# A change to a kernel

A Trainium2 kernel in raw Bass. Each change is traced through the code before it is run; then its result is given, and at the end why.

## The inputs

From the reference program:

~~~python
D_MODEL = 1024
BATCH = 1
SEQ = 128
DEPTH = 2
DEC_BATCH = 1
DEC_SEQ = 512
PAST_LEN = 128
GRID_W = 64
N_MOD = 9
D_FF = 2816
H_MLA = 8
QK_NOPE = 64
ROPE_DIM = 32
V_HD = 64
Q_LORA = 256
KV_LORA = 128
D_MLA = H_MLA * V_HD
MLA_SCALE = (QK_NOPE + ROPE_DIM) ** -0.5
H_RWKV = 4
RWKV_HD = 64
D_RWKV = H_RWKV * RWKV_HD
LORA_WA = 64
LORA_G = 128
RWKV_COLS = 3 * D_RWKV + 4 * LORA_WA + LORA_G
DECAY_SCALE = 0.6065306597126334
RWKV_GN_EPS = 64e-5
H_RET = 4
RET_DK = 64
RET_DV = 64
D_RET = H_RET * RET_DV
RET_CHUNK = 128
RET_COLS = 2 * H_RET * RET_DK + 3 * D_RET
RET_GN_EPS = 1e-5
D_MIX = D_MLA + D_RWKV + D_RET
IN_COLS = Q_LORA + KV_LORA + ROPE_DIM + RWKV_COLS + RET_COLS
ROPE_BASE = 10000.0
Q_BLOCK = 128
NORM_EPS = 1e-6
kernel_name = 'hybrid_mla_rwkv7_retention_prefix_dit_step'
_drawn_inputs = setup_inputs
def setup_inputs(seed: int = 0) -> dict:
    key = jax.random.key(seed)
    keys = jax.random.split(key, 40)
    counter = [0]
    def nk():
        kk = keys[counter[0]]
        counter[0] += 1
        return kk
    def nrm(shape, s=1.0):
        return s * jax.random.normal(nk(), shape, jnp.float32)
    def gain(shape):
        return 1.0 + nrm(shape, 0.05)
    rwkv_off = jnp.array([0.0, 0.0, 0.0, 0.0, 0.85, 1.0, 0.0, 1.0], jnp.float32)[None, :, None]
    rwkv_sc = jnp.array([0.5, 0.5, 0.5, 0.5, 0.05, 0.05, 0.1, 0.05], jnp.float32)[None, :, None]
    return {
        'x_prompt': nrm((BATCH, SEQ, D_MODEL)),
        'x_sample': nrm((DEC_BATCH, DEC_SEQ, D_MODEL)),
        'cache_mla_ckv': nrm((DEC_BATCH, DEPTH, PAST_LEN, KV_LORA)),
        'cache_mla_krope': nrm((DEC_BATCH, DEPTH, PAST_LEN, ROPE_DIM)),
        'state_rwkv': nrm((DEC_BATCH, DEPTH, 2, H_RWKV, RWKV_HD, RWKV_HD), 0.5),
        'state_ret': nrm((DEC_BATCH, DEPTH, 2, H_RET, RET_DK, RET_DV), 0.5),
        'c': nrm((DEC_BATCH, D_MODEL)),
        'c_ctx': nrm((D_MODEL,)),
        'norm_g': gain((DEPTH, 6, D_MODEL)),
        'w_mod': nrm((DEPTH, D_MODEL, N_MOD * D_MODEL), D_MODEL ** -0.5),
        'b_mod': nrm((DEPTH, N_MOD * D_MODEL), 0.02),
        'ffn_wi': nrm((DEPTH, 2, D_MODEL, 2 * D_FF), D_MODEL ** -0.5),
        'ffn_wo': nrm((DEPTH, 2, D_FF, D_MODEL), D_FF ** -0.5),
        'w_in': nrm((DEPTH, D_MODEL, IN_COLS), D_MODEL ** -0.5),
        'w_out': nrm((DEPTH, D_MIX, D_MODEL), D_MIX ** -0.5),
        'mla_norm_q': gain((DEPTH, Q_LORA)),
        'mla_norm_kv': gain((DEPTH, KV_LORA)),
        'mla_wq_up': nrm((DEPTH, Q_LORA, H_MLA * (QK_NOPE + ROPE_DIM)), Q_LORA ** -0.5),
        'mla_wkv_up': nrm((DEPTH, KV_LORA, H_MLA * (QK_NOPE + V_HD)), KV_LORA ** -0.5),
        'rwkv_mu': jax.random.uniform(nk(), (DEPTH, RWKV_COLS), jnp.float32),
        'rwkv_vec': rwkv_off + rwkv_sc * nrm((DEPTH, 8, D_RWKV)),
        'rwkv_lora_up': nrm((DEPTH, 4, LORA_WA, D_RWKV), 0.5 * LORA_WA ** -0.5),
        'rwkv_g_up': nrm((DEPTH, LORA_G, D_RWKV), LORA_G ** -0.5),
        'ret_gn': gain((DEPTH, 2, D_RET)),
    }
def setup_inputs(seed=0):
    import zlib
    import numpy as np
    out = dict(_drawn_inputs(seed))
    spreads = {}
    factors = {'cache_mla_ckv': 2.959, 'cache_mla_krope': 5.228, 'state_rwkv': 12.058, 'mla_norm_q': 8.0}
    for name, (base, spread) in spreads.items():
        noise = np.random.default_rng([zlib.crc32(name.encode()), seed]).standard_normal(out[name].shape)
        drawn = base * np.exp(spread * noise) if base else spread * noise
        out[name] = __import__('jax').numpy.asarray(drawn.astype(out[name].dtype))
    for name, factor in factors.items():
        out[name] = (out[name] * factor).astype(out[name].dtype)
    return out
~~~

## The kernel

This version passes the check below. Parts that the changes do not touch are left out, as marked.

~~~python
from contextlib import ExitStack
import numpy as np
import concourse.bass as bass
from concourse import mybir
F32 = mybir.dt.float32
F32R = mybir.dt.float32r
ALU = mybir.AluOpType
ACT = mybir.ActivationFunctionType
AX = mybir.AxisListType.X
P = 128
D = 1024
KD = D // P
DEPTH = 2
LAT, CTX, PAST = 512, 128, 128
TOK = LAT + CTX
NT = TOK // P
NL = LAT // P
D_FF = 2816
NF = D_FF // P
H_MLA, NOPE, ROPE, VHD = 8, 64, 32, 64
# ... lines 21 to 30 left out
SUBS = ("ffn", "mix", "ffn")
# ... lines 32 to 52 left out
LOW_SLOT = {"ffn": (10, 11, 13), "mix": (7, 8, 8)}
CUT_SLOT = {"ffn": (12, 14), "mix": (6, 7)}
GATE_SLOT = {"ffn": (5, 6, 7, 8), "mix": (4, 4, 5, 5)}
# ... lines 56 to 68 stand in the diff
def wa_bank(c, d):
    return 6 + d if c == 0 else (5 + 2 * d) ^ flip(c - 1)
def side_bank(c, b):
# ... lines 72 to 83 left out
        self.at, self.end = start, start + size
# ... lines 85 to 89 left out
def build(nc, i, o):
    ctx = ExitStack()
    with ctx:
        base = (nc.sbuf_base + 127) // 128 * 128
        whole = Fixed(base, nc.sbuf_usable_end - base)
        def place(name, shape, at, dt=F32):
# ... lines 96 to 133 left out
        part_hi = [place(f"part_hi{s}", [P, HK, P], r_hi + at, F32R) for s, at in enumerate(part_at)]
        part_lo = [place(f"part_lo{s}", [P, HK, P], r_lo + at, F32R) for s, at in enumerate(part_at)]
# ... lines 136 to 141 left out
        sum3_lo = [place(f"sum3_lo{k}", [P, 2, HT], at, F32R)
                   for k, at in enumerate((at_gates + s_words, r_wor + 4 * s_words))]
        sums = [place(f"sums{b}", [P, HK, HT], r_act + 4 * 5 * D + b * s_words) for b in range(2)]
        f_p1, f_p5, f_u2, f_s2 = (place(name, [P, HT], at_sg + 4 * HT * n)
                                  for n, name in enumerate(("f_p1", "f_p5", "f_u2", "f_s2")))
# ... lines 147 to 165 left out
        wm0 = [place(f"wm0_{n}", [P, KD, MOD_UNIT * P], at) for n, at in enumerate(
            [r_big, r_big + 16384, r_act + 36864, r_mod])]
        PS = ctx.enter_context(nc.psum_tensor("PS", [P, 8, 512], F32))
# ... lines 169 to 309 left out
        sml = keep("sml", [P, 40])
# ... lines 311 to 332 left out
        Pm = keep("Pm", [P, 2, TOK], rb)
# ... lines 334 to 338 left out
        mx = keep("mx", [P, 40], rb)
        nb = keep("nb", [P, 40], rb)
        rsum = keep("rsum", [P, 40], rb)
# ... lines 342 to 390 left out
        kk = keep("kk", [P, 2, RWW], rb)
# ... lines 392 to 403 left out
        X = [keep(f"X{d}", [P, NH, P], rq) for d in range(2)]
# ... lines 405 to 432 left out
        GN = ((yc, sqg, gst), (yc2, sqg2, gst2))
        S = {}
        def stage(name, per):
            S[name] = Stage(ctx.enter_context(nc.semaphore(name)), per)
        def series(name, per, *names):
            s_ = ctx.enter_context(nc.semaphore(name))
            for turn, one in enumerate(names):
                S[one] = Stage(s_, per, turn, len(names))
        stage("mix_columns", 16)
        stage("mla_tables", 16 * 6)
        stage("mla_weights", 16)
        stage("ret_tables", 16 * 10)
        stage("lora_tables", 16 * 6)
        stage("rwkv_tables", 16 * 2)
        stage("finish_tables", 16 * 2)
        stage("rwkv_states", 16 * 2)
        stage("mix_stored", 16 * 4)
        for name, per in (("rs_q", 3), ("kr", 3), ("kr_all", 1), ("kr_rest", 3), ("q_mm", 8), ("q_top", 8),
                          ("q_rope", 24), ("k_mm", 4), ("k_even", 4), ("k_odd", 4), ("v_mm", 6),
                          ("v_out", 6), ("s_mm", 40), ("p_exp", 40), ("pv", 40)):
            stage(name, per)
        series("probs_turned", 40, "p_T5", "p_T")
        series("probs_turned_out", 40, "pt5", "pt")
        series("squares_gained", 1, "sq_qkv", "q_gained")
        series("mean_squares", 1, "ms_q", "ms_kv")
        series("kv_latent", 1, "rc_kv", "ckv")
        series("kv_sums", 1, "ss_qkv", "rt_kv")
        series("cached_kv", 1, "co_T", "co")
        series("row_maxima", 40, "s_max", "s_bias")
        series("attended", 5, "r_inv", "o_out")
        for name, per in (("rot_mm", 4), ("rot_sin", 4), ("rot_cos", 4), ("roped", 4), ("kt_T", 5), ("kt_out", 5),
                          ("v_decayed", 5), ("kv_mm", 5), ("kv_out", 5), ("ret_chain", 12), ("rs_mm", 5), ("rs_masked", 5),
                          ("q_decayed", 4), ("ro_mm", 5), ("ret_in", 2)):
            stage(name, per)
        for name, per in (("gn_sq", 10), ("gn_scaled", 10), ("g_silu", 1), ("g_gain", 5)):
            stage(name, per)
        series("gated", 5, "g_mul", "ret_o")
        series("gn_statistics", 10, "gn_sum", "gn_mean", "gn_centred")
        stage("gn_ss", 10)
        series("gn_rstd", 10, "gn_ms", "gn_rs")
        for name, per in (("mix_constants", 5), ("nbr_sum", 9), ("own_part", 9), ("shifted", 9), ("kk_inv", 4), ("lora_act", 2)):
            stage(name, per)
        series("chunk_tensor", 5, "wa_mm", "cs_mm", "tok_T")
        series("chunk_scalar", 5, "w_tanh", "a_tanh", "decays", "p_inv", "alpha_tok", "kappa_tok")
        series("chunk_vector", 5, "w_bias", "w_sig", "a_sig", "pc", "alpha", "rho", "b_a", "beta", "rk", "beta_tok", "v_tok",
               "bv")
        series("chunk_gpsimd", 5, "kd_a", "kd", "kd_sum", "kappa")
        series("solve_products", 5, "lb_mm0", "lb_mm1", "lk_mm0", "lk_mm1", "lv_mm0", "lv_mm1")
        series("masked_products", 5, "lm40", "lm41")
        series("chunk_rows_out", 5, "lb0", "lb1", "lko0", "lko1")
# ... lines 483 to 489 stand in the diff
        stage("t10", 30)
        stage("t11", 30)
        series("solve_results", 5, "gh_mm0", "gh_mm1", "fin_mm0", "fin_mm1", "yl_mm0", "yl_mm1")
        series("gh_out", 5, "gh0", "gh1")
        series("yl", 5, "yl_out0", "yl_out1")
        series("n", 5, "n_out0", "n_out1")
        series("mt_rg", 4, "mt_out0", "rg_out0", "mt_out1", "rg_out1")
        for d in range(2):
            for name, per in (("x", 50), ("xt", 10), ("dx_mm", 25)):
                stage(name + str(d), per)
        for name, per in (("gate_mm", 5), ("gate_out", 5), ("cols_T", 6), ("cols_out", 6)):
            stage(name, per)
        series("states", 3, "st_mm", "st_out")
        series("latent_y", 4, "y_mm", "y_sum")
        series("all_columns", 2, "all_T", "all_out")
        series("rwkv_finish", 5, "y_dirs", "y_gain", "y_bonus", "rwkv_o")
        def until(eng, l, name, k):
            if S[name].per * l + k > 0:
                eng.wait_ge(S[name].sem, S[name].value(l, k))
        def PP(bank, at, n):
            return PSF[:, bank * 512 + at:bank * 512 + at + n]
        def mix_tables(sp, l):
# ... lines 512 to 514 left out
            for dst, src in ((cosm[:], i["cosm"]), (sinm[:], i["sinm"]), (wk[:], i["wk"][l]), (wv[:], i["wv"][l]),
                             (ckvT[:, 0:PAST], i["ckvc"][l]), (krT[0:ROPE, 0:PAST], i["krc"][l])):
                sp.dma_start(dst, src).then_inc(S["mla_tables"].sem, 16)
        def mix_sync(sp, l):
# ... lines 519 to 522 left out
            for dst, src in ((permT[:], i["permT"]), (dmask[:], i["dmask"]), (xi[:], i["xi"]), (zeta[:], i["zeta"]),
                             (gch[:], i["gch"]), (rgn[:], i["rgn"][l]),
                             (Rall[:, 0, 0, :, :], i["st_ret"][l][:, 0]), (Rall[:, NL - 1, 1, :, :], i["st_ret"][l][:, 1])):
                sp.dma_start(dst, src).then_inc(S["ret_tables"].sem, 16)
            until(sp, l, "q_rope", 24)
            until(sp, l, "co", 1)
            for dst, src in ((cosr[:], i["cosr"]), (sinr[:], i["sinr"])):
                sp.dma_start(dst, src).then_inc(S["ret_tables"].sem, 16)
# ... lines 531 to 536 left out
            for dst, src in ((v01[:], i["v01"][l]), (upw[:], i["upw"][l]), (upa[:], i["upa"][l]), (hsel[:], i["hsel"]),
                             (tri[:], i["tri"]), (lvl[:], i["lvl"])):
                sp.dma_start(dst, src).then_inc(S["lora_tables"].sem, 16)
            until(sp, l, "ret_o", 5)
            for dst, src in ((id64[:], i["id64"]), (mask2[:], i["mask2"])):
                sp.dma_start(dst, src).then_inc(S["rwkv_tables"].sem, 16)
            until(sp, l, "o_out", 5)
            until(sp, l, "mix_stored", 48)
            for dst, src in ((STa[:, 0, 0, :, :], i["st_rwkv"][l][:, 0]),
                             (STa[:, NL - 1, 1, :, :], i["st_rwkv"][l][:, 1])):
                sp.dma_start(dst, src).then_inc(S["rwkv_states"].sem, 16)
            until(sp, l, "wa_mm", 5)
            until(sp, l, "w_bias", 5)
            for dst, src in ((gup[:], i["gup"][l]), (v7[:], i["v7"][l])):
                sp.dma_start(dst, src).then_inc(S["finish_tables"].sem, 16)
# ... lines 552 to 555 left out
        def split(bank, rows=P):
            return ((0, 384, PSF[0:rows, bank * 512 + P:bank * 512 + 512]),
                    (384, TOK, PSF[0:rows, bank * 512 + 512:bank * 512 + 768]))
        def mix_squares(pe, l):
            until(pe, l, "sq_qkv", 1)
            pe.wait_ge(s_me, MOD_FIRST + 1 + MOD_STAGES.index(3 * l + 1))
# ... lines 562 to 568 left out
        def mix_tensor(pe, l):
            n = 3 * l + 1
            def keys(hp, b):
                for c in range(2):
                    mm = pe.matmul(PP(b, P, 384) if c == 0 else PP(b + 1, 0, 384), wk[:, hp * P:(hp + 1) * P],
# ... lines 574 to 605 left out
            vals(4, 2)
            until(pe, l, "v_out", 2)
            vals(5, 3)
# ... lines 609 to 615 stand in the diff
                else:
                    until(pe, l, "v_out", 6)
                    query_out(1)
# ... lines 619 to 627 left out
                    for a, z, dst in split(b):
                        mm = pe.matmul(dst, q, KT[0:96, h, a:z], start=True, stop=True)
                else:
# ... lines 631 to 637 stand in the diff
                    pe.transpose(PP(2 * (x_ % 2), 0, P), Pm[:, x_ % 2, 4 * P:5 * P], ident[:]).then_inc(S["p_T5"].sem, 1)
                for kt in range(4 if t < NL else 1):
# ... lines 640 to 649 stand in the diff
                        at = slice(half * 64, (half + 1) * 64)
                        mm = pe.matmul(PS[at, 5, h * VHD:(h + 1) * VHD],
                                       PT[:, x_ % 2, kt * P + half * 64:kt * P + (half + 1) * 64],
                                       V[:, kt if t < NL else 5, h * VHD:(h + 1) * VHD], start=(kt == 0),
                                       stop=(kt == nk - 1))
                mm.then_inc(S["pv"].sem, 1)
# ... lines 656 to 673 left out
            def kv(t):
# ... lines 675 to 678 left out
                for h in range(NH):
                    ft, pr = divmod(h, 2)
# ... lines 681 to 684 left out
            def ret_scores(t):
# ... lines 686 to 689 left out
                for h in range(NH):
                    ft, pr = divmod(h, 2)
                    r = slice(pr * HD, (pr + 1) * HD)
# ... lines 693 to 695 left out
            def ret_out(t):
# ... lines 697 to 700 left out
                def dst(d, h):
                    ft, pr = divmod(h, 2)
                    return PS[:, 6 + pr, (2 * d + ft) * HD:(2 * d + ft + 1) * HD]
                for d in range(2):
                    for h in range(NH):
                        for at in (slice(0, 64), slice(64, P)):
                            mm = pe.matmul(dst(d, h)[at], Sm[:, h, d, at], retv[:, t, h * HD:(h + 1) * HD],
                                           start=(d == 0 and h < 2), stop=(t == NL and d == 1 and h >= 2))
                if t < NL:
                    for d in range(2):
                        for h in range(NH):
                            ft, pr = divmod(h, 2)
                            r = slice(pr * HD, (pr + 1) * HD)
# ... lines 714 to 716 left out
            def beside(x_):
# ... lines 718 to 720 left out
                if x_ == 5:
                    query_out(7)
                    pe.transpose(PS[:, 6, 0:P], ckvT[:, PAST + LAT:PAST + TOK], ident[:])
                    pe.transpose(PS[:, 6, P:P + ROPE], mz[0:ROPE, 3, LAT:TOK], ident[0:ROPE, 0:ROPE])\
# ... lines 725 to 731 left out
                if 0 <= x_ - OUT_STEP < 2 * NT:
                    t, part = divmod(x_ - OUT_STEP, 2)
                    if part == 0:
                        ret_scores(t)
                    else:
                        ret_out(t)
                if x_ == 30:
# ... lines 739 to 749 stand in the diff
            for x_ in range(40):
                if x_ < 5:
                    if x_ in (1, 3):
# ... lines 753 to 764 left out
        def first_half_out(a_, l, q):
            n, j = 3 * l + 1, q % 2
            a_.wait_ge(s_in, u0(n) + q + 1)
            src = PP(3 * j, P, TOK)
            if q < 2 or q in (6, 7):
                dst = {0: mz[:, 0, :], 1: mz[:, 2, :], 6: rqk[:, 0, :], 7: rqk[:, 2, :]}[q]
                a_.activation(dst, src, ACT.Copy).then_inc(s_ea, 1)
            elif q < 8:
                f = {2: RW_R, 3: RW_K, 4: RW_V, 5: RW_ZW}[q]
                a_.activation(rwz[:, f, 1:1 + LAT], src[:, 0:LAT], ACT.Copy)
                a_.activation(rwz[:, f, 2 + LAT:2 + TOK], src[:, LAT:TOK], ACT.Copy).then_inc(s_ea, 1)
            elif q == 8:
                a_.activation(rwz[:, RW_ZG, 1:1 + 384], src[:, 0:384], ACT.Copy).then_inc(s_ea, 1)
# ... lines 778 to 783 left out
        def mix_scalar_ahead(a_, l, q):
# ... lines 785 to 790 left out
            if q == 7:
                until(a_, l, "sq_qkv", 1)
                for k in range(2):
                    m = a_.activation(mz[:, k, :], mz[:, k, :], ACT.Copy, scale=mcol[:, C_GQ + k:C_GQ + k + 1])
# ... lines 795 to 802 left out
        def mix_scalar(a_, l, first_cuts):
# ... lines 804 to 819 left out
            top(0, 6)
            top(1, 0)
            vals(4)
# ... lines 823 to 837 stand in the diff
                    until(a_, l, "p_T5", x_ + 1)
                    a_.activation(PT[:, x_ % 2, 512:TOK], PP(2 * (x_ % 2), 0, P), ACT.Copy).then_inc(S["pt5"].sem, 1)
                until(a_, l, "p_T", x_ + 1)
                w = 512 if t < NL else P
                a_.activation(PT[:, x_ % 2, 0:w], PS[:, 4, 0:w], ACT.Copy).then_inc(S["pt"].sem, 1 if t < NL else 2)
            def beside(x_):
# ... lines 844 to 855 left out
                t, part = divmod(x_ - OUT_STEP - 2, 2)
                if part == 0 and 0 <= t < NT:
# ... lines 858 to 860 left out
                if x_ == 27:
                    lora_tanh(a_, l, RW_ZG)
                if x_ == 29:
# ... lines 864 to 871 stand in the diff
                if x_ < 5:
                    top(x_ + 3, 6)
                pt(x_)
# ... lines 875 to 891 left out
        def gn_square(a_, l, x_):
# ... lines 893 to 895 left out
            yc_, sqg_, _ = GN[x_ // NT]
            a_.activation(sqg_[:, x_ % 2, :], yc_[:, x_ % 2, :], ACT.Square).then_inc(S["gn_sq"].sem, 1)
        def second_half_out(v_, l, q):
# ... lines 899 to 908 left out
            elif q < 8:
                f = {2: RW_R + 1, 3: RW_K + 1, 4: RW_V + 1, 5: RW_ZA}[q]
                v_.tensor_copy(rwz[:, f, 1:1 + GA[1]], hi_)
                v_.tensor_copy(rwz[:, f, 1 + GA[1]:1 + LAT], lo_[:, 0:P])
                v_.tensor_copy(rwz[:, f, 2 + LAT:2 + TOK], lo_[:, P:2 * P]).then_inc(s_eb, 1)
            elif q == 8:
                v_.tensor_copy(rwz[:, RW_ZG, 1 + 384:1 + LAT], PS[:, 3 * j + 1, 0:P])
                v_.tensor_copy(rwz[:, RW_ZG, 2 + LAT:2 + TOK], PS[:, 3 * j + 1, P:2 * P]).then_inc(s_eb, 1)
            else:
                dst = retv if q == 11 else gts[:, :, (q - 9) * 256:(q - 8) * 256]
                v_.tensor_copy(dst[:, 2:5, :], PP(3 * j + 1, 0, 768).rearrange("p (t n) -> p t n", t=3)).then_inc(s_eb, 1)
        def gn_stats(v_, l, x_, src):
            yc_, _, gst_ = GN[x_ // NT]
            sl = x_ % 2
            v_.reduce_sum(gst_[:, sl, 0, :].rearrange("p (q r) -> p q r", r=2), src, AX).then_inc(S["gn_sum"].sem, 1)
# ... lines 924 to 926 left out
            v_.tensor_tensor(yc_[:, sl, :].rearrange("p (q r v) -> p q r v", r=2, v=HD), src,
# ... lines 928 to 930 left out
        def gn_squares(v_, l, x_):
            _, sqg_, gst_ = GN[x_ // NT]
            until(v_, l, "gn_sq", x_ + 1)
            v_.reduce_sum(gst_[:, x_ % 2, 2, :], sqg_[:, x_ % 2, :].rearrange("p (g v) -> p g v", v=HD), AX)\
                .then_inc(S["gn_ss"].sem, 1)
        def gn_scale(v_, l, x_):
            yc_, _, gst_ = GN[x_ // NT]
# ... lines 938 to 941 left out
        def mix_vector_ahead(v_, l, q):
            n = 3 * l + 1
            mm_ = lambda name, k: until(v_, l, name, k)
            if q == 8:
                mod_write(v_, MOD_STAGES.index(n), *MOD_SHARES[n])
            if q == 9:
                mm_("ss_qkv", 1)
                v_.tensor_scalar(sml[:, 0:NT], PS[:, 6, 0:NT], 1.0 / QL, NORM_EPS, ALU.mult, ALU.add)\
                    .then_inc(S["ms_q"].sem, 1)
                v_.tensor_scalar(rtmp[:], PP(6, P, TOK), 1.0 / KVL, NORM_EPS, ALU.mult, ALU.add).then_inc(S["ms_kv"].sem, 1)
# ... lines 952 to 962 left out
        def mix_vector(v_, l, first_cuts):
# ... lines 964 to 986 left out
            v_.tensor_copy(KT[64:96, 0:2, :], krT[0:32, :].unsqueeze(1).broadcast_to([32, 2, PAST + TOK]))\
                .then_inc(S["kr_all"].sem, 1)
            q_rope(0, 6)
# ... lines 990 to 1005 stand in the diff
                    .then_inc(S["o_out"].sem, 1)
            def rope_sin(f):
# ... lines 1008 to 1010 left out
                v_.tensor_tensor(rot[:, f % 2, :], PP(6, P, TOK), sinr[:], ALU.mult).then_inc(S["rot_sin"].sem, 1)
# ... lines 1012 to 1043 left out
            def beside(x_):
# ... lines 1045 to 1057 left out
                t, part = divmod(x_ - OUT_STEP, 2)
                if part == 0 and 0 <= t < NT:
                    masked(t)
                if part == 0 and 0 < t <= NT:
                    gn_squares(v_, l, t - 1)
                if part == 1 and 0 <= t < NT:
# ... lines 1064 to 1066 left out
                    gn_stats(v_, l, t, PS[:, 6:8, 0:256].rearrange("p r (q v) -> p q r v", v=HD))
                if part == 1 and 0 < t < NT:
                    finish(t - 1)
# ... lines 1070 to 1089 stand in the diff
            row_max(1)
# ... lines 1091 to 1102 stand in the diff
            until(po, l, "gn_ss", x_ + 1)
            po.tensor_scalar(gst_[:, x_ % 2, 2, :], gst_[:, x_ % 2, 2, :], 1.0 / HD, eps, ALU.mult, ALU.add)\
                .then_inc(S["gn_ms"].sem, 1)
            until(po, l, "gn_ms", x_ + 1)
            po.tensor_tensor(gst_[:, x_ % 2, 3, :], gst_[:, x_ % 2, 2, :], powe[:], ALU.pow).then_inc(S["gn_rs"].sem, 1)
        def mix_gpsimd(po, l):
            until(po, l, "ms_q", 1)
            po.tensor_tensor(sml[:, 8:8 + NT], sml[:, 0:NT], powe[:, 0:NT], ALU.pow).then_inc(S["rs_q"].sem, 1)
            until(po, l, "rs_q", 1)
            po.tensor_scalar(sml[:, 16:16 + NT], sml[:, 8:8 + NT], MLA_SCALE, None, ALU.mult).then_inc(S["rs_q"].sem, 2)
# ... lines 1113 to 1156 left out
        def rows(h):
            return slice((h % 2) * HD, (h % 2 + 1) * HD)
        def shift_scalar(a_, l, f):
            until(a_, l, "mix_constants", 5)
            until(a_, l, "nbr_sum", f + 1)
            a_.activation(rwz[:, f, 1:RWW - 1], rwz[:, f, 1:RWW - 1], ACT.Copy, scale=mcon[:, 0, f:f + 1])\
# ... lines 1163 to 1175 left out
        def shift_gpsimd(po, l):
# ... lines 1177 to 1181 left out
            po.tensor_scalar(sml[:, 32:34], mcol[:, C_V5:C_V5 + 2], -1.0, 1.0, ALU.mult, ALU.add)\
# ... lines 1183 to 1186 left out
            po.memset(rwz[:, :, 1 + LAT:2 + LAT], 0.0)
            po.memset(rwz[:, :, RWW - 2:RWW], 0.0).then_inc(S["mix_constants"].sem, 1)
        def key_sums(pe, l):
            until(pe, l, "kk_sq", 1)
            until(pe, l, "lora_tables", 96)
            until(pe, l, "gn_centred", 5)
            for t in range(NT):
                for ft in range(2):
# ... lines 1195 to 1208 stand in the diff
            mm.then_inc(S["kk_back"].sem, 1)
        def prep_tensor(pe, l, c, part):
            cols = slice(rw_col(c), rw_col(c) + P)
            if part == 0:
# ... lines 1213 to 1220 left out
                for d in range(2):
                    r, bank = rows(d), wa_bank(c, d)
                    pe.matmul(PS[:, bank, 0:DR], rwz[r, RW_ZW, cols], upw[r, :], start=True, stop=True)
                    for ft in range(2):
                        mm = pe.matmul(PS[:, bank, DR + ft * P:DR + (ft + 1) * P], upa[r, ft * P:(ft + 1) * P],
                                       rwz[r, RW_ZA, cols], start=True, stop=True)
                mm.then_inc(S["wa_mm"].sem, 1)
# ... lines 1228 to 1234 stand in the diff
                    for ft in range(2):
                        mm = pe.matmul(PS[:, cs_bank(c) + d, ft * 256:(ft + 1) * 256],
                                       sgw[:, d * DR + ft * P:d * DR + (ft + 1) * P], tri[:, d, :], start=True,
                                       stop=True)
                mm.then_inc(S["cs_mm"].sem, 1)
            elif part == 2:
                until(pe, l, "alpha", c + 1)
# ... lines 1242 to 1249 stand in the diff
                        pe.transpose(PS[:, side_bank(c, 0), at], E[c % 2][:, d, ft, 0, :], ident[:])
                        pe.transpose(PS[:, side_bank(c, 2), at], kd[:, d, ft, :], ident[:])
            else:
                until(pe, l, "beta", c + 1)
                until(pe, l, "rk", c + 1)
                for d in range(2):
                    for ft in range(2):
                        at = slice((2 * d + ft) * P, (2 * d + ft + 1) * P)
                        pe.transpose(PS[:, side_bank(c, 1), at], ab[:, d, ft, :], ident[:])
                for ft in range(2):
                    pe.transpose(PS[:, side_bank(c, 3), ft * P:(ft + 1) * P], rwz[:, RW_V + ft, cols], ident[:])
# ... lines 1261 to 1263 left out
        def rwkv_tensor(pe, l):
            def prep(c, part):
                prep_tensor(pe, l, c, part)
            def inner(c, which, d):
                s = c % 2
                src, name = ((ab, "lb"), (kd, "lk"))[which]
# ... lines 1270 to 1275 left out
                else:
                    until(pe, l, "o_out", 5)
# ... lines 1278 to 1281 left out
                for h in range(NH):
                    r = rows(h)
                    bank = (2 * d + h % 2 + (0 if which else 4)) ^ flip(c)
                    mm = pe.matmul(PS[:, bank, (h // 2) * 256:(h // 2 + 1) * 256],
                                   src[r, d, h // 2, :], E[s][r, d, h // 2, :, :], start=True, stop=True)
                mm.then_inc(S[f"{name}_mm{d}"].sem, 1)
            def group(bank, width, lhs, rhs):
                for h in range(NH):
                    mm = pe.matmul(PS[:, bank, h * width:(h + 1) * width], lhs(h), rhs(h), start=True, stop=True)
                return mm
            def halves_of(dst, lhs, rhs, start=True, stop=True):
                for half in (slice(0, 64), slice(64, P)):
                    mm = pe.matmul(dst[half], lhs[:, half], rhs, start=start, stop=stop)
                return mm
            def blocks(bank, lhs, rhs):
                for h in range(NH):
                    for j in range(4):
                        at = slice(j * QUAD, (j + 1) * QUAD)
# ... lines 1300 to 1302 left out
            def pairs(d):
                return [tuple(slice(j * QUAD, (j + 1) * QUAD) for j in ((2 * q, 2 * q + 1) if d == 0 else (2 * q + 1, 2 * q)))
# ... lines 1305 to 1549 left out
        def mix_turn(pe, l, t):
# ... lines 1551 to 1557 left out
            for k in range(KD):
                src = mla_o[:, t, k * P:(k + 1) * P] if k < 4 else Yls[:, t, (k - 4) * P:(k - 3) * P] if k < 6 \
# ... lines 1560 to 1573 left out
        def prep_scalar(a_, l, c, part):
            s = c % 2
            if part == 0:
                if c:
                    for d in range(2):
                        until(a_, l, f"lb_mm{d}", c)
                    until(a_, l, "tok_T", c)
                until(a_, l, "w_bias", c + 1)
                a_.activation(sgw[:], sgw[:], ACT.Tanh, scale=0.5).then_inc(S["w_tanh"].sem, 1)
                for d in range(2):
                    for ft in range(2):
                        q = 2 * d + ft
                        m = a_.activation(ab[:, d, ft, :], PS[:, wa_bank(c, d), DR + ft * P:DR + (ft + 1) * P], ACT.Tanh,
                                          bias=half[:, q:q + 1], scale=0.5)
                m.then_inc(S["a_tanh"].sem, 1)
            elif part == 1:
                until(a_, l, "cs_mm", c + 1)
                if c >= 2:
                    for d in range(2):
                        until(a_, l, f"rg_out{d}", c - 1)
                        until(a_, l, f"fin_mm{d}", c - 1)
                if c == 0:
                    until(a_, l, "ret_o", 5)
                m = a_.activation(E[s][:].rearrange("p d f e t -> p (d f e t)"), PP(cs_bank(c), 0, 1024), ACT.Exp)
                m.then_inc(S["decays"].sem, 1)
            elif part == 2:
                if c:
                    until(a_, l, "kappa", c)
                    until(a_, l, "beta", c)
                a_.activation(Pinv[:].rearrange("p d f t -> p (d f) t"),
                              PP(cs_bank(c), 0, 1024).rearrange("p (q e t) -> p q e t", q=4, e=2)[:, :, 1, :],
                              ACT.Exp, scale=-1.0).then_inc(S["p_inv"].sem, 1)
            else:
                until(a_, l, "tok_T", c + 1)
                if c >= 2:
                    for d in range(2):
                        until(a_, l, f"gh_mm{d}", c - 1)
                        until(a_, l, f"fin_mm{d}", c - 1)
                for d in range(2):
                    m = a_.activation(R[s][d][:, :, 0:HD],
                                      PS[:, side_bank(c, 0), d * DR:(d + 1) * DR].rearrange("p (h k) -> p h k", h=NH), ACT.Copy)
                m.then_inc(S["alpha_tok"].sem, 1)
                a_.activation(kptok[:, s, :, :], PS[:, side_bank(c, 2), :].rearrange("p (d n) -> p d n", d=2), ACT.Copy)\
                    .then_inc(S["kappa_tok"].sem, 1)
        def rwkv_scalar(a_, l, first_cuts):
# ... lines 1619 to 1621 left out
            def prep(c, part):
                prep_scalar(a_, l, c, part)
            def beside(lv):
# ... lines 1625 to 1628 left out
                if 0 <= t < 3:
# ... lines 1630 to 1634 left out
                    cols = slice(t * P, (t + 1) * P)
                    a_.activation(act[0][:, 0:4, cols], PS[:, 2, :].rearrange("p (k t) -> p k t", k=4), ACT.Copy)
                    a_.activation(act[0][:, 6:8, cols], PS[:, 3, 0:256].rearrange("p (k t) -> p k t", k=2), ACT.Copy)\
# ... lines 1638 to 1664 left out
            def diagonal(c):
                until(a_, l, "x0", 10 * c + 10)
                until(a_, l, "gh_mm0", c)
                for q in range(4):
                    at = slice(q * QUAD, (q + 1) * QUAD)
# ... lines 1670 to 1726 left out
        def key_inverses(v_, l):
            until(v_, l, "kk_inv", 2)
            v_.tensor_scalar(kn[:], kn[:], 1e-12, None, ALU.add).then_inc(S["kk_inv"].sem, 1)
            until(v_, l, "kk_inv", 3)
# ... lines 1731 to 1739 stand in the diff
        def level_packs(v_, l):
            until(v_, l, "four", 1)
            for d in range(2):
                v_.reduce_sum(packed[:, d, :, :], lvl[:, 1 - d, 2:5, :].rearrange("p l (j c) -> p l c j", c=QUAD), AX)
            v_.reduce_sum(stack32, ident[:].rearrange("p (j c) -> p c j", c=QUAD), AX).then_inc(S["packed"].sem, 1)
# ... lines 1745 to 1747 left out
        def prep_vector(v_, l, c, part):
            mm_ = lambda name, k: until(v_, l, name, k)
            s = c % 2
            cols = slice(rw_col(c), rw_col(c) + P)
            bc = lambda t: t.unsqueeze(1).broadcast_to([P, 2, 2, P])
            if part == 0:
# ... lines 1754 to 1760 left out
                for d in range(2):
                    at = slice(d * DR, (d + 1) * DR)
                    m = v_.tensor_tensor(sgw[:, at], PS[:, wa_bank(c, d), 0:DR], v01[:, at], ALU.add)
                m.then_inc(S["w_bias"].sem, 1)
            elif part == 1:
                mm_("w_tanh", c + 1)
                v_.tensor_scalar(sgw[:], sgw[:], 0.5, 0.5, ALU.mult, ALU.add).then_inc(S["w_sig"].sem, 1)
                mm_("a_tanh", c + 1)
                v_.tensor_scalar(ab[:], ab[:], 0.5, 0.5, ALU.mult, ALU.add).then_inc(S["a_sig"].sem, 1)
            elif part == 2:
# ... lines 1771 to 1774 left out
                v_.tensor_tensor(E[s][:, :, :, 0, :], E[s][:, :, :, 0, :], bc(kk[:, :, cols]), ALU.mult)\
                    .then_inc(S["alpha"].sem, 1)
            elif part == 3:
                v_.tensor_tensor(E[s][:, :, :, 1, :], E[s][:, :, :, 1, :], bc(rwz[:, RW_R:RW_R + 2, cols]), ALU.mult)\
# ... lines 1779 to 1781 left out
                v_.tensor_tensor(ab[:], ab[:], bc(kk[:, :, cols]), ALU.mult).then_inc(S["b_a"].sem, 1)
# ... lines 1783 to 1787 left out
                for ft in range(2):
                    m = v_.scalar_tensor_tensor(out=rk[:, ft, :], in0=rk[:, ft, :],
                                                scalar=mcol[:, C_V6 + ft:C_V6 + ft + 1],
                                                in1=rwz[:, RW_R + ft, cols], op0=ALU.mult, op1=ALU.mult)
                m.then_inc(S["rk"].sem, 1)
            elif part == 4:
# ... lines 1794 to 1807 left out
        def rwkv_vector(v_, l, first_cuts):
# ... lines 1809 to 1811 left out
            def prep(c, part):
                prep_vector(v_, l, c, part)
# ... lines 1814 to 1975 left out
        def rwkv_gpsimd(po, l):
            until(po, l, "mix_constants", 5)
            until(po, l, "lora_tables", 96)
            def prep(c):
                cols = slice(rw_col(c), rw_col(c) + P)
# ... lines 1981 to 2044 left out
        def mod_fold(dve, p, slot, z):
# ... lines 2046 to 2051 left out
            dve.reduce_sum(mred[:, slot:slot + 2, z, :],
                           mturn.rearrange("p (u b k) -> p u b k", u=2, k=QUAD), AX).then_inc(s_mr, 1)
# ... lines 2054 to 2069 left out
        def _(sp):
            for dst, src in ((csil, i["ccol"]), (ident, i["ident"]), (bmod, i["bmod"]), (ngc, i["ngc"])):
                sp.dma_start(dst[:], src).then_inc(s_const, 16)
            def load_wi(n, unit, j):
                l, s = divmod(n, 3)
                src = i["win"][l] if SUBS[s] == "mix" else i["wi"][2 * l + s // 2]
# ... lines 2076 to 2078 left out
                sp.dma_start(wi[:, j, :, :].rearrange("p k n -> p (k n)"),
                             src[bass.ds(unit, 1)].rearrange("a p n -> p (a n)")).then_inc(s_wi[j], 16)
# ... lines 2081 to 2100 left out
            def load_wo(n, b):
                l, s = divmod(n, 3)
                src = i["wout"][l] if SUBS[s] == "mix" else i["wo"][2 * l + s // 2]
# ... lines 2104 to 2108 left out
                sp.dma_start(wo[:, V % 2, :, :].rearrange("p k n -> p (k n)"),
                             src[b % 2][OUT_ORDER[SUBS[s]][(b // 2) % OUT_UNITS[SUBS[s]]]]).then_inc(s_wo[V % 2], 16)
# ... lines 2111 to 2149 left out
        def _(pe):
# ... lines 2151 to 2346 left out
        def _(act_):
# ... lines 2348 to 2352 left out
            def square_x(n, t):
# ... lines 2354 to 2358 left out
                act_.activation(out, x[:, t, :], ACT.Square, accum_out=stat[:, 0, t:t + 1]).then_inc(s_sq, 1)
            def h_lower(n, t):
# ... lines 2361 to 2366 left out
                for k in range(4):
                    a = act_.activation(h32[:, t % 2, k, :], PS[:, turn_bank(n, t), k * P:(k + 1) * P], ACT.Identity,
                                        bias=modc[:, shift + k, z:z + 1], scale=affA[:, k, z:z + 1])
# ... lines 2370 to 2410 left out
            def square_y(n, t):
                act_.wait_ge(s_y, 5 * n + t + 1)
                both = PSF[:, OUT_BANK[t] * 512:(OUT_BANK[t] + 2) * 512]
                act_.activation(both, both, ACT.Square, accum_out=stat[:, 2, t:t + 1]).then_inc(s_ysq, 1)
# ... lines 2415 to 2421 left out
            def sum_high(n, m):
# ... lines 2423 to 2430 left out
                if m == 3:
                    act_.wait_ge(s_mm, 2 * MOD_FIRST + MOD_STAGES.index(n) + 1)
# ... lines 2433 to 2594 left out
        def _(dve):
            dve.memset(ones[:], 1.0).then_inc(s_one, 1)
            dve.wait_ge(s_const, 16 * 4)
            dve.reduce_sum(fold[:], ident[:].rearrange("p (a f) -> p f a", f=QUAD), AX).then_inc(s_one, 1)
# ... lines 2599 to 2689 left out
            def sum_low(n, m):
                dve.wait_ge(s_sh, 4 * fast_before(n) + m)
                src = sums[(m - 1) % 2]
# ... lines 2693 to 2891 left out
        def _(pool):
# ... lines 2893 to 2963 left out
def mix_layouts(a, r):
# ... lines 2965 to 3007 left out
    tiles = lambda v: v.reshape(DEPTH, -1, P).transpose(0, 2, 1)
# ... lines 3009 to 3019 left out
        ft, rws = h // 2, slice((h % 2) * HD, (h % 2 + 1) * HD)
# ... lines 3021 to 3088 left out
~~~

## The check

Each version is built for the chip and then run in the instruction-level simulator with its race detector on. The run must end, and the outputs must be finite and agree with the reference within bounds. A version can fail by a data race, a semaphore race, a deadlock, NaN or inf, wrong values, a read of memory that it has not written, or a refusal by the build. The simulator fills memory that was never written with NaN and refuses most reads of bytes that still belong to an earlier tile.

## Change 1, to the kernel above

~~~diff
--- before.py
+++ after.py
@@ -56,13 +56,17 @@
 OUT_ORDER = {"ffn": tuple(range(NF // 2)), "mix": (0, 1, 3, 2)}
 LOAD_SLOT = {"ffn": 6, "mix": 3}
 ROT_STEP, TURN_STEP, OUT_STEP = 9, 14, 20
+TILE_ORDER = (0, 4, 1, 2, 3)
+STEPS = [(t, h) for t in TILE_ORDER for h in range(H_MLA)]
+TILE_END = {t: max(n for n, (u, _) in enumerate(STEPS) if u == t) + 1 for t in range(NT)}
+OUT_TILES = sorted(TILE_END, key=lambda t: TILE_END[t])
 RW_R, RW_K, RW_V, RW_ZW, RW_ZA, RW_ZG = 0, 2, 4, 6, 7, 8
 NRW = 9
 RWW = 644
 def rw_col(t):
     return 1 + P * t if t < NL else 2 + LAT
 C_GQ, C_GKV, C_MU, C_V4, C_V5, C_V6, C_AB, C_N = 0, 2, 3, 12, 14, 16, 18, 22
-KK_BANK = (1, 3)
+KK_BANK = (6, 7)
 STATE_BANK = (7, 5, 7)
 def flip(c):
     return 4 * (c % 2)
@@ -483,7 +487,7 @@
         series("chunk_masks", 5, "lk0", "lk1", "lbm0", "lbm1", "lkm0", "lkm1")
         series("level_tables", 1, "four", "packed", "zg_sig")
         series("key_sums", 1, "kk_sq", "kk_ss")
-        series("keys_normed", 2, "kk_back", "kk")
+        series("keys_normed", 3, "kk_back", "kk")
         series("horner", 15, "b_mm0", "b_mm1")
         series("lak_v", 5, "lv0", "lv1")
         series("level_lx", 25, "t1_mm0", "t1_mm1")
@@ -609,7 +613,7 @@
             query_out(0)
             query(2, 6)
             def scores(x_):
-                t, h = divmod(x_, H_MLA)
+                t, h = STEPS[x_]
                 if x_ >= 2:
                     until(pe, l, "p_exp", x_ - 1)
                     until(pe, l, "pt5", x_ - 1)
@@ -631,7 +635,7 @@
                     mm = pe.matmul(PP(b, P, P), q, KT[0:96, h, PAST + LAT:], start=True, stop=True)
                 mm.then_inc(S["s_mm"].sem, 1)
             def turn(x_):
-                t = x_ // H_MLA
+                t = STEPS[x_][0]
                 until(pe, l, "p_exp", x_ + 1)
                 until(pe, l, "pt", x_)
                 if t < NL:
@@ -640,10 +644,10 @@
                     mm = pe.transpose(PP(4, kt * P, P), Pm[:, x_ % 2, kt * P:(kt + 1) * P], ident[:])
                 mm.then_inc(S["p_T"].sem, 1 if t < NL else 2)
             def values(x_):
-                t, h = divmod(x_, H_MLA)
+                t, h = STEPS[x_]
                 until(pe, l, "pt", x_ + 1)
                 if t and h == 0:
-                    until(pe, l, "o_out", t)
+                    until(pe, l, "o_out", TILE_ORDER.index(t))
                 nk = 5 if t < NL else 1
                 for kt in range(nk):
                     for half in range(2):
@@ -739,11 +743,12 @@
                     key_sums(pe, l)
                 if x_ == 31:
                     prep_tensor(pe, l, 0, 0)
-                if x_ == 32:
-                    key_norms(pe, l, range(NL))
+                if x_ == 33:
+                    key_norms(pe, l, 0)
+                    key_norms(pe, l, 1)
                 if x_ == 34:
-                    key_norms(pe, l, (NL,))
-                if x_ == 35:
+                    key_norms(pe, l, 2)
+                if x_ == 36:
                     prep_tensor(pe, l, 0, 1)
             scores(0)
             scores(1)
@@ -823,15 +828,16 @@
             vals(5)
             top(2, 6)
             def probs(x_):
-                t = x_ // H_MLA
+                t, h = STEPS[x_]
+                c = H_MLA * t + h
                 until(a_, l, "s_bias", x_ + 1)
                 if x_ >= 2:
                     until(a_, l, "p_T", x_ - 1)
                 w = TOK if t < NL else P
-                a_.activation(Pm[:, x_ % 2, 0:w], PP(2 * (x_ % 2), P, w), ACT.Exp, bias=nb[:, x_:x_ + 1],
-                              scale=sml[:, 16 + t:17 + t], accum_out=rsum[:, x_:x_ + 1]).then_inc(S["p_exp"].sem, 1)
+                a_.activation(Pm[:, x_ % 2, 0:w], PP(2 * (x_ % 2), P, w), ACT.Exp, bias=nb[:, c:c + 1],
+                              scale=sml[:, 16 + t:17 + t], accum_out=rsum[:, c:c + 1]).then_inc(S["p_exp"].sem, 1)
             def pt(x_):
-                t = x_ // H_MLA
+                t = STEPS[x_][0]
                 if x_ >= 2:
                     until(a_, l, "pv", x_ - 1)
                 if t < NL:
@@ -864,8 +870,8 @@
                     key_squares(a_, l)
                 if x_ == 32:
                     prep_scalar(a_, l, 0, 0)
-                if x_ in (35, 36):
-                    prep_scalar(a_, l, 0, x_ - 34)
+                if x_ in (36, 37):
+                    prep_scalar(a_, l, 0, x_ - 35)
             until(a_, l, "rs_q", 3)
             probs(0)
             for x_ in range(40):
@@ -990,16 +996,17 @@
             q_rope(1, 0)
             q_rope(2, 6)
             def row_max(x_):
-                t = x_ // H_MLA
+                t, h = STEPS[x_]
+                c = H_MLA * t + h
                 mm_("s_mm", x_ + 1)
-                v_.reduce_max(mx[:, x_:x_ + 1], PP(2 * (x_ % 2), P, TOK if t < NL else P), AX).then_inc(S["s_max"].sem, 1)
+                v_.reduce_max(mx[:, c:c + 1], PP(2 * (x_ % 2), P, TOK if t < NL else P), AX).then_inc(S["s_max"].sem, 1)
                 mm_("s_max", x_ + 1)
-                v_.tensor_scalar(nb[:, x_:x_ + 1], mx[:, x_:x_ + 1], sml[:, 16 + t:17 + t], -1.0, ALU.mult, ALU.mult)\
+                v_.tensor_scalar(nb[:, c:c + 1], mx[:, c:c + 1], sml[:, 16 + t:17 + t], -1.0, ALU.mult, ALU.mult)\
                     .then_inc(S["s_bias"].sem, 1)
             def out(t):
-                mm_("pv", 8 * (t + 1))
+                mm_("pv", TILE_END[t])
                 v_.reciprocal(rinv[:, 8 * t:8 * t + 8], rsum[:, 8 * t:8 * t + 8]).then_inc(S["r_inv"].sem, 1)
-                mm_("r_inv", t + 1)
+                mm_("r_inv", OUT_TILES.index(t) + 1)
                 v_.tensor_tensor(mla_o[:, t, :].rearrange("p (h v) -> p h v", v=VHD),
                                  PS[:, 5, :].rearrange("p (h v) -> p h v", v=VHD),
                                  rinv[:, 8 * t:8 * t + 8].unsqueeze(2).broadcast_to([P, H_MLA, VHD]), ALU.mult)\
@@ -1070,20 +1077,18 @@
                 if x_ == 30:
                     key_roots(v_, l)
                 if x_ == 31:
-                    key_inverses(v_, l)
                     prep_vector(v_, l, 0, 0)
                     finish(NT - 1)
                 if x_ == 32:
-                    keys_normed(v_, l, 0)
-                if x_ == 34:
+                    key_inverses(v_, l)
+                if x_ in (33, 34, 35):
+                    keys_normed(v_, l, x_ - 33)
+                if x_ == 35:
                     prep_vector(v_, l, 0, 1)
-                if x_ == 35:
-                    keys_normed(v_, l, 1)
-                if x_ in (36, 37):
-                    prep_vector(v_, l, 0, x_ - 34)
-                if x_ == 38:
+                if x_ in (37, 38):
+                    prep_vector(v_, l, 0, x_ - 35)
+                if x_ == 39:
                     level_packs(v_, l)
-                if x_ == 39:
                     zg_sigmoid(v_, l)
             until(v_, l, "rs_q", 3)
             row_max(0)
@@ -1091,12 +1096,13 @@
             for x_ in range(40):
                 if x_ < 5:
                     q_rope(x_ + 3, 6)
-                if x_ and x_ % 8 == 0:
-                    out(x_ // 8 - 1)
+                for t in OUT_TILES:
+                    if x_ == TILE_END[t]:
+                        out(t)
                 if x_ + 2 < 40:
                     row_max(x_ + 2)
                 beside(x_)
-            out(4)
+            out(OUT_TILES[-1])
             rwkv_vector(v_, l, first_cuts)
         def gn_pool(po, l, x_, eps):
             gst_ = GN[x_ // NT][2]
@@ -1195,14 +1201,16 @@
                     at = 4 * t + 2 * ft
                     mm = pe.matmul(PS[:, 6, at:at + 2], kk[:, ft, rw_col(t):rw_col(t) + P], hsel[:], start=True, stop=True)
             mm.then_inc(S["kk_ss"].sem, 1)
-        def key_norms(pe, l, tiles):
-            if tiles[0] == 0:
+        def key_norms(pe, l, part):
+            if part == 0:
                 until(pe, l, "kk_inv", 4)
-            else:
+                until(pe, l, "w_bias", 1)
+                until(pe, l, "a_tanh", 1)
+            if part == 2:
                 until(pe, l, "kk", 1)
             for ft in range(2):
-                for t in tiles:
-                    bank, at = (KK_BANK[ft], t * P) if t < NL else (KK_BANK[0], ft * P)
+                for t in range(2 * part, min(2 * part + 2, NT)):
+                    bank, at = KK_BANK[part % 2], 256 * ft + t % 2 * P
                     for h in (2 * ft, 2 * ft + 1):
                         mm = pe.matmul(PS[rows(h), bank, at:at + P], kn[:, 4 * t + h:4 * t + h + 1].broadcast_to([P, HD]),
                                        ident[:], start=True, stop=True)
@@ -1228,7 +1236,7 @@
             elif part == 1:
                 until(pe, l, "w_sig", c + 1)
                 if c == 0:
-                    until(pe, l, "a_tanh", 1)
+                    until(pe, l, "kk", 3)
                 if c:
                     until(pe, l, "lko0", c)
                 for d in range(2):
@@ -1242,8 +1250,6 @@
                 until(pe, l, "kappa", c + 1)
                 until(pe, l, "decays", c + 1)
                 until(pe, l, "p_inv", c + 1)
-                if c == 0:
-                    until(pe, l, "kk", 2)
                 for d in range(2):
                     for ft in range(2):
                         at = slice((2 * d + ft) * P, (2 * d + ft + 1) * P)
@@ -1731,9 +1737,10 @@
             v_.reciprocal(kn[:], kn[:]).then_inc(S["kk_inv"].sem, 1)
         def keys_normed(v_, l, part):
             until(v_, l, "kk_back", part + 1)
-            cols = slice(rw_col(0), rw_col(0) + LAT) if part == 0 else slice(rw_col(NL), rw_col(NL) + P)
+            width = 2 * P if part < 2 else P
+            cols = slice(rw_col(2 * part), rw_col(2 * part) + width)
             for ft in range(2):
-                src = PS[:, KK_BANK[ft], :] if part == 0 else PS[:, KK_BANK[0], ft * P:(ft + 1) * P]
+                src = PS[:, KK_BANK[part % 2], 256 * ft:256 * ft + width]
                 m = v_.scalar_tensor_tensor(out=kk[:, ft, cols], in0=rwz[:, RW_K + ft, cols],
                                             scalar=mcol[:, C_V4 + ft:C_V4 + ft + 1], in1=src, op0=ALU.mult, op1=ALU.mult)
             m.then_inc(S["kk"].sem, 1)
~~~

### Trace

1. Hunks in order.
- Constants: `TILE_ORDER`, `STEPS`, `TILE_END`, `OUT_TILES` are new, and `KK_BANK` goes from (1, 3) to (6, 7).
- Semaphores: the series `keys_normed` goes from 2 to 3 per layer.
- PE attention: `scores`, `turn` and `values` take their tile from `STEPS`, and the `o_out` wait uses the order index.
- PE `beside`: key_norms 0 and 1 at step 33, key_norms 2 at 34, prep part 1 at 36.
- ACT: `nb` and `rsum` are indexed by c = 8t+h, and prep parts 1 and 2 move to 36 and 37.
- DVE: `mx` and `nb` columns, the `out` waits, and key_inverses, keys_normed, prep and level_packs are moved.
- Key helpers: `key_norms` works on pairs of tiles with new waits. prep_tensor part 1 waits `kk` 3 in place of `a_tanh`, and part 2 loses `kk` 2. `keys_normed` gets new columns and banks.

2. The tables by hand. Steps 0-7 are tile 0, 8-15 tile 4, 16-23 tile 1, 24-31 tile 2, 32-39 tile 3. `TILE_END` = {0:8, 4:16, 1:24, 2:32, 3:40} and `OUT_TILES` = [0, 4, 1, 2, 3]. DVE calls out(0) at 8, out(4) at 16, out(1) at 24, out(2) at 32 and out(3) after the loop. The call at 40 is not reached inside range(40), so nothing runs twice.

3. Does PSUM bank 5 stay protected between tiles? `values(8)` has t=4, h=0 and waits `o_out` 1. `values(16)` has t=1 and waits `o_out` 2, which is out(4). `values(32)` waits `o_out` 4, which is out(2). In `out`, the `r_inv` wait is `OUT_TILES.index(t) + 1`, matching its turn. `pv` counts one per step, so `pv` 16 for tile 4 is right.

4. How does a series count? In `probs_turned_out` the members are `pt5`, `pt`; a latent step increments once for each, and a context step has no `pt5` and gives `pt` an increment of 2. That fits only a shared semaphore on which members alternate, with two members giving first(k) = 2k-1 and second(k) = 2k. The Stage class is left out, but `r_inv`/`o_out` and `s_max`/`s_bias` alternate the same way.

5. Does the context tile in the middle break that count? `pt` after step 15 stands at 32. `scores(17)` waits `pt5` 16, value 31, met when `pt(15)` lands at 32. `scores(18)` waits `pt5` 17, value 33, which is pt5 of step 16. `turn(16)` waits `pt` 16 = 32, and `p_T` has the same shape. No early meeting arises, because both increments of a context step come with one instruction.

6. Are the columns of `mx`, `nb` and `rsum` consistent? Step 8 writes c=32, and ACT reads `nb[:, 32:33]` with `sml[:, 20:21]`. `out(4)` reads `rsum[:, 32:40]`, filled by steps 8-15. The tile-4 steps use `KT[..., PAST+LAT:]` and `V[:, 5]`; `vals(5)` is issued before the loop, and head 7's query is already needed at step 7. This part is sound on the printed lines.

7. Banks of the keys. `wa_bank(0, d)` is 6 + d, so wa_mm at step 31 fills banks 6 and 7, read by DVE `w_bias` (31) and ACT `a_tanh` (32). key_norms(0) now writes bank 6 and waits `w_bias` 1 and `a_tanh` 1, which covers both banks. Part 0 writes tiles 0 and 1 at 256*ft + {0, 128} in bank 6, part 1 tiles 2 and 3 in bank 7, part 2 tile 4 at 256*ft in bank 6. `keys_normed` reads the same ranges with width 256 or 128. Values and shapes match.

8. Part 2 reuses bank 6, so PE must wait until DVE's keys_normed(0) has read it. The line is `until(pe, l, "kk", 1)`. In layer 0 the value of `kk` 1 is 2 (the order meant is kk_back1, kk1, kk_back2, kk2, kk_back3, kk3). Which increments can reach 2? At step 33 PE issues `key_norms(pe, l, 0)` and `key_norms(pe, l, 1)`, each ending in `mm.then_inc(S["kk_back"].sem, 1)`, and part 1 has no wait on `kk`. PE alone therefore brings the semaphore to 2 with no work by DVE. The wait for `kk` 1 is met by kk_back1 + kk_back2, or by kk_back1 + kk1. Before the change, part 0 was followed by part 1 only behind `kk` 1, which kept the alternation.

9. Does something else order keys_normed(0) before key_norms(2)? DVE runs it in beside(33), after `row_max(35)`. PE would need a consequence of row_max(36), such as p_exp 37. Around step 34 the printed waits are `scores(36)`: p_exp 35, and `turn(34)`: p_exp 35; even `turn(35)` needs only p_exp 36, which rests on row_max(35). The main loop lines 753-764 are left out, but no printed wait of those steps reaches past row_max(35). `kk` 1 was the only guard.

10. Consequences. The matmul of part 2 can write bank 6 columns 0:128 and 256:384 while DVE still reads them: an overwrite, and a collision by the Trainium skill's page on PSUM, which raises an error for a TensorE write against a VectorE read in one bank and quadrant. The wait itself comes first, however, with unordered increments from PE and DVE on one semaphore.

11. The other waits on this series. DVE part 1 waits `kk_back` 2 = 3: it could be met by three PE increments before kk1 lands, also ambiguous, though kk_back2 is then done. Part 2 waits 5, which needs all of back1-3, kk1 and kk2. PE prep part 1 waits `kk` 3 = 6, all six increments. The removed `kk` 2 wait in part 2 is covered by that one, since part 1 precedes it on PE.

12. Deadlock? key_inverses at DVE 32 feeds `kk_inv` 4 for PE 33. ACT prep 0 at 32 gives a_tanh. DVE w_sig at 35 precedes PE 36, ACT decays follow at 36, and DVE part 2 at 37. No cycle shows. level_packs and zg_sigmoid keep their order on DVE.

13. Weighing. The fault is the wait for `kk` 1 in key_norms(2), which different increments can meet, present on every schedule because nothing orders kk_back2 with kk1. The data race on bank 6 is its follower, reached only after that wait. The forecast is a semaphore race, with a data race as the next likely report.

Verdict before the run: it fails with a semaphore race (chance of passing: 4 in 100).

### Result

The version failed with a data race.

~~~text
PsumBankConflict: PSUM bank conflict (core 0): PE WRITE(PS) and the earlier DVE READ(PS) both use PSUM bank 6, partitions 0-31, and nothing orders them: the earlier instruction is DVE instruction #731 and engine PE is only synchronized with DVE instructions through #727.
Prior Instruction I-30334 : DVE TensorScalarPtr out=[dt.float32@kk_196_set+645:[[1288, 128], [1, 256]]] in=[dt.float32@rwz_133_set+1933:[[5796, 128], [1, 256]], dt.float32@mcol_129_set+13:[[22, 128], [1, 1]], dt.float32@PS_set+3328:[[4096, 128], [1, 256]]] op0=AluOpType.mult reverse0=False op1=AluOpType.mult reverse1=False apply_transpose=False is_tensor_scalar_addr=False is_scalar_tensor_tensor=True is_tensor_tensor_scan=False negate_second_output=False  update:S[keys_normed]++1
Current Instruction I-6637 :  PE Matmult wait:S[keys_normed]>=2 out=[dt.float32@PS_set+3072:[[4096, 64], [1, 128]]] in=[dt.float32@ident_50_set:[[128, 128], [1, 128]], dt.float32@kn_155_set+16:[[20, 128], [0, 64]]] start_tensor_calc=True stop_tensor_calc=True tile_size=(128, 64) tile_position=(0, 0) 
~~~

## Trying a fix

Step 8 found it. PE's write at `PS_set+3072` with `kn_155_set+16` is `key_norms(2)`; its `keys_normed>=2` is met by two `kk_back`. DVE #731 reads `PS_set+3328` in `keys_normed(0)`, while PE knows DVE only through #727. A repair must restore alternation, one part per step.

~~~diff
--- before.py
+++ after.py
@@ -744,9 +744,6 @@
                 if x_ == 31:
                     prep_tensor(pe, l, 0, 0)
-                if x_ == 33:
-                    key_norms(pe, l, 0)
-                    key_norms(pe, l, 1)
-                if x_ == 34:
-                    key_norms(pe, l, 2)
+                if x_ in (33, 34, 35):
+                    key_norms(pe, l, x_ - 33)
                 if x_ == 36:
                     prep_tensor(pe, l, 0, 1)
@@ -1207,6 +1204,6 @@
                 until(pe, l, "w_bias", 1)
                 until(pe, l, "a_tanh", 1)
-            if part == 2:
-                until(pe, l, "kk", 1)
+            if part:
+                until(pe, l, "kk", part)
             for ft in range(2):
                 for t in range(2 * part, min(2 * part + 2, NT)):
~~~

Parts 1 and 2 now wait for counts 2 and 4, so `kk_back` and `kk` alternate up to 6 and bank 6 is read before its reuse. PE at steps 34 and 35 needs only DVE's steps 33 and 34, and `prep_tensor` at 36 needs step 35, so no cycle shows. A left-out wait on `kk` or on the order of `o_out` could still hide a second fault; that is the main remaining risk. Chance of passing: 77 in 100.

The patched version passed the check.

The run confirms that bank 6 is now ordered and that the counts work; the patched version was not run on a chip. It cures the fault but adds more order than needed: part 1 uses bank 7, yet now waits for DVE's part 0, which gives up issuing parts 0 and 1 together. "A repair must restore alternation, one part per step" is too strong: a count that only DVE raises would also do.

## Why change 1 failed

A count on a shared semaphore stands for one engine's turn only while the other engine cannot supply it. `series("keys_normed", 3, "kk_back", "kk")` assumes strict alternation. Before the change, the second call of `key_norms` waited for `kk` 1 before it added its own increment, and that kept the alternation.

A chip could be harmed: the Trainium skill's PSUM page says a TensorE write and a VectorE read in one bank and quadrant at once raise `PSUM_COLLISION` and can return wrong data. Part 2's later writes, at columns 256-383 of the bank, could also overwrite values not yet read. Whether the accesses overlap in time on a chip was not run.

The trace in hindsight. Steps 8 to 10 found the cause and the pair of accesses. Step 13 went wrong in the kind of report. The semaphore race that it names is real by rule: DVE's first `kk` is ordered neither after PE's wait nor after the two `kk_back` that can meet it. But it does not follow that this is what the check reports. Step 9 had found no other printed wait that puts PE behind `keys_normed` part 0, so the bank access was unordered as well, and that is what the run reported.

The ambiguity that step 11 rightly names in DVE's wait for `kk_back` 2 = 3 is gone in the patched version, since `key_norms` part 1 waits for `kk` 1.

To carry over. When a change lets one engine issue two turns of an alternating shared semaphore without waiting for the other, recount which increments can meet each later wait. If the access behind such a wait has no other order, it is a data race as well, and the check may report that one, as it did here.
